# A change to a kernel

A Trainium2 kernel in Tile. Each change is traced through the code before it is run; then its result is given, and at the end why.

## The inputs

From the reference program:

~~~python
D_MODEL = 2048
BATCH = 1
SEQ = 256
DEPTH = 2
CHUNK = 64
EPS = 1e-6
N_EVEN = (DEPTH + 1) // 2
N_ODD = DEPTH // 2
GMLP_BLOCK = 128
A_HEADS = 8
A_HEAD_DIM = D_MODEL // 2 // A_HEADS
D_A = A_HEADS * A_HEAD_DIM
POOL_WINDOWS = (2, 4, 8, 16)
B_GROUPS = len(POOL_WINDOWS)
B_GROUP_DIM = D_MODEL // 2 // B_GROUPS
D_B = B_GROUPS * B_GROUP_DIM
C_HEADS = 16
Q_LORA = 512
KV_LORA = 512
NOPE_DIM = 128
ROPE_DIM = 64
V_DIM = 128
ROPE_THETA = 10000.0
Q_BLOCK = 128
D_FF = -(-8 * D_MODEL // (3 * 256)) * 256
kernel_name = "hybrid_gmlp_pool_mla_stream_trunk"
_drawn_inputs = setup_inputs
def setup_inputs(seed: int = 0) -> dict:
    key = jax.random.key(seed)
    ks = jax.random.split(key, 24)
    f32 = jnp.float32
    def w(k, shape, fan_in):
        return jax.random.normal(k, shape, f32) * (fan_in ** -0.5)
    def gain(k, shape):
        return 1.0 + 0.05 * jax.random.normal(k, shape, f32)
    return {
        'x': jax.random.normal(ks[0], (BATCH, SEQ, D_MODEL), f32),
        'g_mix': gain(ks[1], (DEPTH, D_MODEL)),
        'g_ffn': gain(ks[2], (DEPTH, D_MODEL)),
        'g_final': gain(ks[3], (D_MODEL,)),
        'w_in_ab': w(ks[4], (N_EVEN, D_MODEL, 2 * D_A + D_B), D_MODEL),
        'g_v': gain(ks[5], (N_EVEN, D_A)),
        'w_s': w(ks[6], (N_EVEN, A_HEADS, GMLP_BLOCK, GMLP_BLOCK), GMLP_BLOCK),
        'b_s': 1.0 + 0.1 * jax.random.normal(ks[7], (N_EVEN, A_HEADS, GMLP_BLOCK), f32),
        'w_pool': w(ks[8], (N_EVEN, B_GROUPS, B_GROUP_DIM, B_GROUP_DIM), B_GROUP_DIM),
        'pool_scale': 1.0 + 0.1 * jax.random.normal(ks[9], (N_EVEN, D_B), f32),
        'w_out_ab': w(ks[10], (N_EVEN, D_A + D_B, D_MODEL), D_A + D_B),
        'w_in_c': w(ks[11], (N_ODD, D_MODEL, Q_LORA + KV_LORA + ROPE_DIM), D_MODEL),
        'g_cq': gain(ks[12], (N_ODD, Q_LORA)),
        'g_ckv': gain(ks[13], (N_ODD, KV_LORA)),
        'w_uq': w(ks[14], (N_ODD, Q_LORA, C_HEADS * (NOPE_DIM + ROPE_DIM)), Q_LORA),
        'w_ukv': w(ks[15], (N_ODD, KV_LORA, C_HEADS * (NOPE_DIM + V_DIM)), KV_LORA),
        'w_out_c': w(ks[16], (N_ODD, C_HEADS * V_DIM, D_MODEL), C_HEADS * V_DIM),
        'w_gate': w(ks[17], (DEPTH, D_MODEL, D_FF), D_MODEL),
        'w_up': w(ks[18], (DEPTH, D_MODEL, D_FF), D_MODEL),
        'w_down': w(ks[19], (DEPTH, D_FF, D_MODEL), D_FF),
    }
def setup_inputs(seed=0):
    import zlib
    import numpy as np
    out = dict(_drawn_inputs(seed))
    spreads = {}
    factors = {'g_v': 3.106, 'g_cq': 8.0, 'g_ckv': 6.845}
    for name, (base, spread) in spreads.items():
        noise = np.random.default_rng([zlib.crc32(name.encode()), seed]).standard_normal(out[name].shape)
        drawn = base * np.exp(spread * noise) if base else spread * noise
        out[name] = __import__('jax').numpy.asarray(drawn.astype(out[name].dtype))
    for name, factor in factors.items():
        out[name] = (out[name] * factor).astype(out[name].dtype)
    return out
~~~

## The kernel

This version passes the check below. Parts that the changes do not touch are left out, as marked.

~~~python
from contextlib import ExitStack
import concourse.bass as bass
import concourse.tile as tile
from concourse import mybir
from concourse._compat import with_exitstack
from concourse.masks import make_identity
F32 = mybir.dt.float32
F32R = mybir.dt.float32r
AF = mybir.ActivationFunctionType
ALU = mybir.AluOpType
AX = mybir.AxisListType
P = 128
D = 2048
T = 256
KD = D // P
DFF = 5632
NF = DFF // P
PARTS = (4, 4, 3)
SEVEN = (3, 5, 7)
AHEAD = 2
EPS = 1e-6
NH = 16
SM = (128 + 64) ** -0.5
WIN = (2, 4, 8, 16)
SPLIT = 1024
@with_exitstack
def trunk(ctx: ExitStack, tc: tile.TileContext, a: dict, out: bass.AP):
    nc = tc.nc
    pool = lambda name, bufs, **kw: ctx.enter_context(tc.tile_pool(name=name, bufs=bufs, **kw))
    const = pool("const", 1)
    big = pool("big", 1)
    raws = pool("raws", 3)
    whs = pool("whs", 6)
# ... lines 34 to 36 left out
    ps_mm = pool("ps_mm", 4, space=bass.MemoryType.PSUM)
    ps_sm = pool("ps_sm", 4, space=bass.MemoryType.PSUM)
    def stage(**bufs):
        st = ExitStack()
        return st, *(st.enter_context(tc.tile_pool(name=n, bufs=b)) for n, b in bufs.items())
    def ev(shape, dtype=F32):
        return evs.tile([P, *shape], dtype, name="ev")
    x = big.tile([P, 2, D], F32, name="x")
    xs = big.tile([P, KD, 2 * T], F32R, name="xs")
    pending = []
    gains = const.tile([P, a["gains"].shape[1]], F32, name="gains")
    nc.scalar.dma_start(out=gains, in_=a["gains"])
    rope_c = const.tile([P, T], F32, name="rope_c")
    rope_s = const.tile([P, T], F32, name="rope_s")
    cnt = const.tile([P, 16], F32, name="cnt")
    g_at = {}
    at = 0
# ... lines 54 to 56 left out
    def gain(name, i):
        return gains[:, g_at[name] + i:g_at[name] + i + 1]
    ones = const.tile([P, P], F32, name="ones")
    nc.vector.memset(ones, 1.0)
    ident = const.tile([P, P], F32, name="ident")
    make_identity(nc, ident)
    mhalf = const.tile([P, 2], F32, name="mhalf")
    nc.vector.memset(mhalf, -0.5)
    half = const.tile([P, 2], F32, name="half")
    nc.vector.memset(half, 0.5)
    warm = const.tile([P, 1], F32, name="warm")
    nc.scalar.activation(out=warm, in_=ones[:, 0:1], func=AF.Gelu_apprx_tanh)
    ps = ps_sm.tile([P, 512], F32, name="sm")
    for _ in range(10):
        nc.tensor.matmul(ps[:, :P], lhsT=ones, rhs=ones, start=True, stop=True)
    def split_weights(src, n):
        raw = raws.tile([P, 2 * SPLIT], F32, name="raw")
        nc.sync.dma_start(out=raw[:, :n], in_=src)
        return split_raw(raw, n)
    def split_raw(raw, n, step=SPLIT):
        parts = []
        for o in range(0, n, step):
            m = min(step, n - o)
            wh = whs.tile([P, SPLIT], F32R, name="wh")
            wl = wls.tile([P, SPLIT], F32R, name="wl")
            nc.scalar.activation(out=wh[:, :m], in_=raw[:, o:o + m], func=AF.Copy)
            nc.vector.tensor_tensor(out=wl[:, :m], in0=raw[:, o:o + m], in1=wh[:, :m].bitcast(F32), op=ALU.subtract)
            parts.append((wh, wl, m))
        return parts
    def column(w, nk, moving):
        ps = ps_mm.tile([P, 2 * T], F32, name="mm")
        k = 0
        for o in range(0, nk * P, 2 * SPLIT):
            n = min(2 * SPLIT, nk * P - o)
            for wh, wl, m in split_weights(w[:, o:o + n], n):
                for j in range(m // P):
                    product(ps, wh[:, j * P:(j + 1) * P], wl[:, j * P:(j + 1) * P], moving[:, k, :], k == 0, k == nk - 1)
                    k += 1
                    if k % 4 == 0:
                        next_pending()
        return ps
    def next_pending(n=1):
        for _ in range(min(n, len(pending))):
            pending.pop(0)()
    def product(ps, wh, wl, mv, first, last):
        if last and not first:
            nc.tensor.matmul(ps[:, :T], lhsT=wl, rhs=mv[:, :T], start=False, stop=False)
            nc.tensor.matmul(ps, lhsT=wh, rhs=mv, start=False, stop=True)
        else:
            nc.tensor.matmul(ps, lhsT=wh, rhs=mv, start=first, stop=False)
            nc.tensor.matmul(ps[:, :T], lhsT=wl, rhs=mv[:, :T], start=False, stop=last)
    def short_product(ps, wh, wl, mv, first, last):
        nc.tensor.matmul(ps[:, :T], lhsT=wh, rhs=mv[:, :T], start=first, stop=False)
        nc.tensor.matmul(ps[:, :T], lhsT=wh, rhs=mv[:, T:], start=False, stop=False)
        nc.tensor.matmul(ps[:, :T], lhsT=wl, rhs=mv[:, :T], start=False, stop=last)
    def columns(w, nk, nm, moving):
        per = (2 * SPLIT) // (nk * P)
        for m0 in range(0, nm, per):
            n = min(per, nm - m0)
            parts = split_weights(w[:, m0 * nk * P:(m0 + n) * nk * P], n * nk * P)
            for i in range(n):
                ps = ps_mm.tile([P, 2 * T], F32, name="mm")
# ... lines 119 to 124 left out
    def gather_halves(ps):
        c = ev([T])
        nc.scalar.activation(out=c, in_=ps[:, T:], func=AF.Copy)
        s = ev([T])
        nc.vector.tensor_tensor(out=s, in0=ps[:, :T], in1=c, op=ALU.add)
        return s
    def split_into(dst, src, scale=None):
        if scale is None:
            nc.scalar.activation(out=dst[:, :T], in_=src, func=AF.Copy)
            nc.vector.tensor_tensor(out=dst[:, T:], in0=src, in1=dst[:, :T].bitcast(F32), op=ALU.subtract)
        else:
            nc.scalar.activation(out=dst[:, :T], in_=src, func=AF.Copy, scale=scale)
            nc.vector.scalar_tensor_tensor(out=dst[:, T:], in0=src, scalar=scale, in1=dst[:, :T].bitcast(F32),
                                           op0=ALU.mult, op1=ALU.subtract)
    def add_square(acc, src, first):
        if first:
            nc.scalar.activation(out=acc, in_=src, func=AF.Square)
        else:
            sq = ev([T])
            nc.scalar.activation(out=sq, in_=src, func=AF.Square)
            nc.vector.tensor_tensor(out=acc, in0=acc, in1=sq, op=ALU.add)
    def rstd_of(accs, n):
        ps = ps_sm.tile([P, 512], F32, name="sm")
        for t in range(2):
            for i, acc in enumerate(accs):
                nc.tensor.matmul(ps[:, t:t + 1], lhsT=acc[:, t * P:(t + 1) * P], rhs=ones[:, 0:1], start=i == 0, stop=i == len(accs) - 1)
        v = stat.tile([P, 2], F32, name="rstd_v")
        nc.vector.tensor_scalar(out=v, in0=ps[:, :2], scalar1=1.0 / n, scalar2=EPS, op0=ALU.mult, op1=ALU.add)
        tok = stat.tile([P, 2], F32, name="rtok")
        nc.gpsimd.tensor_tensor(out=tok, in0=v, in1=mhalf, op=ALU.pow)
        return tok
    def spread(tok):
        ps = ps_sm.tile([P, 512], F32, name="sm")
        for t in range(2):
            nc.tensor.matmul(ps[:, t * P:(t + 1) * P], lhsT=tok[:, t:t + 1].broadcast_to([P, P]), rhs=ident, start=True, stop=True)
        return ps[:, :T]
    def kept(ps, scale=1.0):
        r = stat.tile([P, T], F32, name="rstd")
        nc.scalar.activation(out=r, in_=ps, func=AF.Copy, scale=scale)
        return r
    def token_product(ps, hi, lo, wh, wl, first, last):
        nc.tensor.matmul(ps, lhsT=hi, rhs=wh, start=first, stop=False)
        nc.tensor.matmul(ps, lhsT=hi, rhs=wl, start=False, stop=False)
        nc.tensor.matmul(ps, lhsT=lo, rhs=wh, start=False, stop=last)
    def block(parts, i):
        wh, wl, _ = parts[i // 2]
        s = slice(i % 2 * 512, i % 2 * 512 + 512)
        return wh[:, s], wl[:, s]
    def token_halves(nk, moving, evict, chunks):
        held = []
        for t in range(2):
            ps = ps_mm.tile([P, 512], F32, name="mm")
            for k in range(nk):
                if t == 0 and k % 4 == 0:
                    held.append(next(chunks))
                hi = moving[:, k, t * P:(t + 1) * P]
                lo = moving[:, k, T + t * P:T + (t + 1) * P]
                token_product(ps, hi, lo, *block(held[k // 4], k % 4), k == 0, k == nk - 1)
            evict(t, ps)
    def token_major(w, k0, nk, blocks, moving, evict, chunks=None):
        for c in blocks:
            pss = [ps_mm.tile([P, 512], F32, name="mm") for _ in range(2)]
            for i in range(0, nk, 4):
                if chunks is None:
                    parts = split_weights(w[c, :, (k0 + i) * 512:(k0 + i + 4) * 512], 2048)
                else:
                    parts = next(chunks)
                for k in range(i, i + 4):
                    wh, wl = block(parts, k - i)
                    for t in range(2):
                        hi = moving[:, k, t * P:(t + 1) * P]
                        lo = moving[:, k, T + t * P:T + (t + 1) * P]
                        token_product(pss[t], hi, lo, wh, wl, k == 0, k == nk - 1)
                next_pending(2)
            evict(c, pss)
    def turned(src, put):
        pt = ps_sm.tile([P, 512], F32, name="sm")
        for j in range(2):
            for t in range(2):
                o = j * T + t * P
                nc.tensor.transpose(pt[:, o:o + P], src(t, j), ident)
        put(pt)
    def into_trunk(w, k0, nk, moving, g, sums, chunks=None, scaled=None):
        def turn(m, src):
            def put(pt):
                for j in range(2):
                    split_into(xs[:, m + j, :], pt[:, j * T:(j + 1) * T], gain(g, m + j))
            def put_pair(pt):
                xg = ev([2, T])
                for j in range(2):
                    nc.scalar.activation(out=xg[:, j, :], in_=pt[:, j * T:(j + 1) * T], func=AF.Copy, scale=gain(g, m + j))
                seven = m // 2 in SEVEN
                if seven:
                    a11, a21, a12, a22 = xg[:, 0, :P], xg[:, 0, P:], xg[:, 1, :P], xg[:, 1, P:]
                    f = ev([3, P])
                    s1, s2, s4 = (f[:, i, :] for i in range(3))
                    nc.vector.tensor_tensor(out=s1, in0=a21, in1=a22, op=ALU.add)
                    nc.vector.tensor_tensor(out=s2, in0=s1, in1=a11, op=ALU.subtract)
                    nc.vector.tensor_tensor(out=a21, in0=a11, in1=a21, op=ALU.subtract)
                    nc.vector.tensor_tensor(out=s4, in0=a12, in1=s2, op=ALU.subtract)
                nc.scalar.activation(out=xs[:, m:m + 2, :T], in_=xg, func=AF.Copy)
                nc.vector.tensor_tensor(out=xs[:, m:m + 2, T:], in0=xg, in1=xs[:, m:m + 2, :T].bitcast(F32), op=ALU.subtract)
                if not seven:
                    return
                q = scaled["forms"][:, SEVEN.index(m // 2), :, :, :]
                nc.scalar.activation(out=q[:, 0, :, :], in_=f, func=AF.Copy)
                nc.vector.tensor_tensor(out=q[:, 1, :, :], in0=f, in1=q[:, 0, :, :].bitcast(F32), op=ALU.subtract)
            turned(src, put_pair if scaled else put)
        def turn_scaled(c):
            xn = []
            def two(m):
                for t in range(2 if m == 0 else 0):
                    e = ev([512])
                    nc.scalar.activation(out=e, in_=x[:, t, c * 512:(c + 1) * 512], func=AF.Copy, scale=scaled["by"][:, t:t + 1])
                    xn.append(e)
                turn(4 * c + m, lambda t, j: xn[t][:, (m + j) * P:(m + j + 1) * P])
            pending.extend([lambda: two(0), lambda: two(2)])
        def evict(c, pss):
            s = slice(c * 512, (c + 1) * 512)
            for t in range(2):
                nc.vector.tensor_tensor(out=x[:, t, s], in0=pss[t], in1=x[:, t, s], op=ALU.add)
            if g is None:
                return
            for t in range(2):
                sq = ev([512])
                nc.scalar.activation(out=sq, in_=x[:, t, s], func=AF.Square, accum_out=sums[:, t, c:c + 1])
            if g == "final":
                for t in range(2):
                    nc.vector.tensor_tensor(out=x[:, t, s], in0=x[:, t, s], in1=gfin[:, s], op=ALU.mult)
            elif scaled is None:
                for m in (4 * c, 4 * c + 2):
                    pending.append(lambda m=m: turn(m, lambda t, j: x[:, t, (m + j) * P:(m + j + 1) * P]))
            elif c == 2:
                scaled["by"], scaled["back"] = trunk_rstd(sums[:, :, :3], 1536, back=True)
                for b in range(3):
                    turn_scaled(b)
            elif c == 3:
                turn_scaled(3)
        if g != "final":
            token_major(w, k0, nk, range(4), moving, evict, chunks)
            return
        def finish(t, ps):
            s = slice(1536, 2048)
            y = x[:, t, s]
            nc.vector.tensor_tensor(out=y, in0=ps, in1=y, op=ALU.add)
            sq = ev([512])
            nc.scalar.activation(out=sq, in_=y, func=AF.Square, accum_out=sums[:, t, 3:4])
            v = stat.tile([P, 1], F32, name="rstd_s")
            nc.vector.tensor_reduce(out=v, in_=sums[:, t, :], axis=AX.X, op=ALU.add)
            nc.vector.tensor_scalar(out=v, in0=v, scalar1=1.0 / D, scalar2=EPS, op0=ALU.mult, op1=ALU.add)
            r = stat.tile([P, 1], F32, name="rtok")
            nc.gpsimd.tensor_tensor(out=r, in0=v, in1=mhalf[:, 0:1], op=ALU.pow)
            for c in (0, 2, 1, 3):
                z = x[:, t, c * 512:(c + 1) * 512]
                if c < 2:
                    nc.scalar.activation(out=z, in_=z, func=AF.Copy, scale=r)
                elif c == 2:
                    nc.vector.tensor_scalar(out=z, in0=z, scalar1=r, scalar2=None, op0=ALU.mult)
                else:
                    nc.vector.scalar_tensor_tensor(out=z, in0=z, scalar=r, in1=gfin[:, s], op0=ALU.mult, op1=ALU.mult)
                nc.sync.dma_start(out=out[:, t, c * 512:(c + 1) * 512], in_=z)
        token_major(w, k0, nk, range(3), moving, evict, chunks)
        token_halves(nk, moving, finish, chunks)
    def trunk_rstd(sums, n=D, back=False):
        v = stat.tile([P, 2], F32, name="rstd_s")
        nc.vector.tensor_reduce(out=v, in_=sums, axis=AX.X, op=ALU.add)
        nc.vector.tensor_scalar(out=v, in0=v, scalar1=1.0 / n, scalar2=EPS, op0=ALU.mult, op1=ALU.add)
        tok = stat.tile([P, 2], F32, name="rtok")
        nc.gpsimd.tensor_tensor(out=tok, in0=v, in1=mhalf, op=ALU.pow)
        if not back:
            return tok
        inv = stat.tile([P, 2], F32, name="rback")
        nc.gpsimd.tensor_tensor(out=inv, in0=v, in1=half, op=ALU.pow)
        return tok, inv
    def hidden():
        return big.tile([P, KD, 2 * T], F32R, name="hid")
    def forms():
        return big.tile([P, len(SEVEN), 2, 3, P], F32R, name="ckv")
    gfin = None
    def token_sums():
        return stat.tile([P, 2, 4], F32, name="tsum")
    vg = big.tile([P, 2, 1024], F32, name="ckv")
    vss = stat.tile([P, 2, 2], F32, name="vss")
    sums = big.tile([P, 8 + KD, T], F32, name="hid")
    acc, sq, xin = sums[:, :4, :], sums[:, 4:8, :], sums[:, 8:, :]
    pss = [[ps_mm.tile([P, 512], F32, name="mm") for t in range(2)] for c in range(2)]
    for k0 in range(0, KD, 2):
        raw = raws.tile([P, 2 * SPLIT], F32, name="raw")
        if k0 == 0:
            for k in range(2):
                nc.sync.dma_start(out=xin[:, k, :], in_=a["x"][:, k, :])
                for c in range(2 * k, 2 * k + 2):
                    nc.sync.dma_start(out=raw[:, c * 512:(c + 1) * 512], in_=a["w_v0"][0][:, c * 512:(c + 1) * 512])
        else:
            nc.sync.dma_start(out=xin[:, k0:k0 + 2, :], in_=a["x"][:, k0:k0 + 2, :])
            nc.sync.dma_start(out=raw, in_=a["w_v0"][k0 // 2])
        step = SPLIT if k0 else 512
        for k in (k0, k0 + 1):
            split_into(xs[:, k, :], xin[:, k, :], gain("mix0", k))
            parts = split_raw(raw[:, (k - k0) * 1024:(k - k0 + 1) * 1024], 1024, step)
            for c in range(2):
                wh, wl, _ = parts[c * 512 // step]
                s = slice(c * 512 % step, c * 512 % step + 512)
                for t in range(2):
                    hi = xs[:, k, t * P:(t + 1) * P]
                    lo = xs[:, k, T + t * P:T + (t + 1) * P]
                    nc.tensor.matmul(pss[c][t], lhsT=hi, rhs=wh[:, s], start=k == 0, stop=False)
# ... lines 332 to 355 left out
    vv = stat.tile([P, 2], F32, name="vv")
    nc.vector.tensor_tensor(out=vv, in0=vss[:, :, 0], in1=vss[:, :, 1], op=ALU.add)
    nc.vector.tensor_scalar(out=vv, in0=vv, scalar1=1.0 / 1024, scalar2=EPS, op0=ALU.mult, op1=ALU.add)
    vr = stat.tile([P, 2], F32, name="vr")
# ... lines 360 to 362 left out
    PAD = 16
    st, att, qpool = stage(att=1, qpool=2)
    pa = att.tile([P, 2, PAD + T], F32, name="pa")
    pb = att.tile([P, 2, PAD + T], F32, name="pb")
# ... lines 367 to 369 left out
    diff = big.tile([P, 4, 2 * T], F32R, name="sums")
    def pool_group(g, z):
# ... lines 372 to 376 left out
        d = att.tile([P, 2, T], F32, name="dd")
        nc.vector.scalar_tensor_tensor(out=d, in0=cur[:, :, PAD:], scalar=1.0 / win, in1=z[:, :, PAD:], op0=ALU.mult, op1=ALU.subtract)
        h = stat.tile([P, 2, 16], F32, name="head")
# ... lines 380 to 383 left out
    def pool_product(g):
        parts = split_weights(a["w_pool"][:, g * 512:(g + 1) * 512], 512)
        wh, wl, _ = parts[0]
        for i in range(2):
            ps = ps_mm.tile([P, 2 * T], F32, name="mm")
            for k in range(2):
                s = slice((i * 2 + k) * P, (i * 2 + k + 1) * P)
                short_product(ps, wh[:, s], wl[:, s], diff[:, 2 * (g % 2) + k, :], k == 0, k == 1)
            m = 2 * g + i
            split_into(ab[:, 8 + m, :], ps[:, :T], gain("pool", m))
    for g in range(4):
        z = qpool.tile([P, 2, PAD + T], F32, name="qn")
# ... lines 396 to 405 left out
    for m in range(8):
# ... lines 407 to 409 left out
        ps = column(a["w_u0"][m], KD, xs)
# ... lines 411 to 416 left out
        mix = ps_sm.tile([P, 512], F32, name="sm")
# ... lines 418 to 425 left out
    st.close()
    sums, scaled = token_sums(), {"forms": forms()}
    into_trunk(a["w_o0"], 0, KD, ab, "ffn0", sums, scaled=scaled)
    def quad_seven(raw):
        sums = big.tile([P, 2048], F32, name="sums")
        sub = lambda out, p, q: nc.vector.tensor_tensor(out=out, in0=p, in1=q, op=ALU.subtract)
        b = [raw[:, i * 512:(i + 1) * 512] for i in range(4)]
        t1, t3, t2, t4 = (sums[:, i * 512:(i + 1) * 512] for i in range(4))
        sub(sums[:, :1024], raw[:, 512:1536], raw[:, :1024])
        parts = split_raw(raw[:, 1024:], 1024)
        nc.vector.tensor_tensor(out=t2, in0=t3, in1=b[0], op=ALU.add)
        sub(t4, b[3], t2)
        parts += split_raw(sums[:, 1024:], 1024)
        parts += split_raw(raw[:, :512], 512)
        parts += split_raw(sums[:, :1024], 1024)
        return dict(zip(("b22", "b21", "t2", "t4", "b11", "", "t1", "t3"), (block(parts, i) for i in range(8))))
    def quad_eight(raw):
        parts = split_raw(raw, 2048)
        return dict(zip(("b11", "b12", "b22", "b21"), (block(parts, i) for i in range(4))))
    def chunks_of(layer):
        wgu, wd = a[f"w_gu{layer}"], a[f"w_d{layer}"]
        todo = []
        at = 0
        for n in PARTS:
            for c in range(at, at + n):
                for j in range(KD // 2):
                    todo.append((wgu[c, j], quad_seven if j in SEVEN else quad_eight))
            for c in range(4):
                for i in range(0, 4 * n, 4):
                    todo.append((wd[c, :, (4 * at + i) * 512:(4 * at + i + 4) * 512], lambda raw: split_raw(raw, 2048)))
            at += n
        ready = []
        for n in range(len(todo)):
            while len(ready) <= AHEAD and todo:
                src, split = todo.pop(0)
                raw = raws.tile([P, 2 * SPLIT], F32, name="raw")
                nc.sync.dma_start(out=raw, in_=src)
                ready.append(split(raw))
            yield ready.pop(0)
    def feed_forward(layer, sums, scaled, g_next):
        chunks = chunks_of(layer)
        forms = scaled["forms"]
        f = None
        after = token_sums()
        at = 0
        st, hds = stage(hds=2)
        copy = lambda ps: (e := ev([512]), nc.scalar.activation(out=e, in_=ps, func=AF.Copy))[0]
        add = lambda out, p, q: nc.vector.tensor_tensor(out=out, in0=p, in1=q, op=ALU.add)
        for part, n in enumerate(PARTS):
            hid = hidden()
            for c in range(n):
                c11, c12, c21, c22 = (ps_mm.tile([P, 512], F32, name="mm") for _ in range(4))
                open_ = set()
                def sum_into(ps, left, right, last):
                    token_product(ps, *left, *right, id(ps) not in open_, last)
                    open_.add(id(ps))
                for j in range(KD // 2):
                    w = next(chunks)
                    lasting = j == KD // 2 - 1
                    x11, x21, x12, x22 = ((xs[:, k, t * P:(t + 1) * P], xs[:, k, T + t * P:T + (t + 1) * P])
                                          for k in (2 * j, 2 * j + 1) for t in range(2))
                    if j not in SEVEN:
                        for xk, bg, bu in (((x11, x21), "b11", "b12"), ((x12, x22), "b21", "b22")):
                            for x_t, pg, pu in ((xk[0], c11, c12), (xk[1], c21, c22)):
                                sum_into(pg, x_t, w[bg], False)
                                sum_into(pu, x_t, w[bu], pu is c22 and xk[0] is x12 and j == max(set(range(KD // 2)) - set(SEVEN)))
                    else:
                        if j == SEVEN[0]:
                            p1, p6, p5, p7 = (ps_sm.tile([P, 512], F32, name="sm") for _ in range(4))
                        q = forms[:, SEVEN.index(j)]
                        s1, s2, s4 = ((q[:, 0, i, :], q[:, 1, i, :]) for i in range(3))
                        sum_into(c11, x12, w["b21"], lasting)
                        sum_into(c12, s4, w["b22"], lasting)
                        sum_into(c21, x22, w["t4"], lasting)
                        sum_into(p1, x11, w["b11"], lasting)
                        sum_into(p6, s2, w["t2"], lasting)
                        sum_into(p5, s1, w["t1"], lasting)
                        sum_into(p7, x21, w["t3"], lasting)
                    if j in (1, 2):
                        next_pending(2)
                    if j == KD // 2 - 2:
                        e22 = copy(c22)
                if f is None:
                    f = stat.tile([P, 2], F32, name="factor")
                    nc.vector.tensor_tensor(out=f, in0=trunk_rstd(sums), in1=scaled["back"], op=ALU.mult)
                e11, e12, e21, u2 = copy(c11), copy(c12), copy(c21), copy(p6)
                u4 = ev([512])
                add(e11, p1, e11)
                add(u2, p1, u2)
                add(u4, p5, u2)
                add(u2, p7, u2)
                add(e21, u2, e21)
                add(u2, p5, u2)
                add(e12, u4, e12)
                add(e22, u2, e22)
                hd = []
                for t, (g, u) in enumerate(((e11, e12), (e21, e22))):
                    nc.scalar.activation(out=g, in_=g, func=AF.Silu, scale=f[:, t:t + 1])
                    h = hds.tile([P, 512], F32, name="hd")
                    nc.vector.scalar_tensor_tensor(out=h, in0=u, scalar=f[:, t:t + 1], in1=g, op0=ALU.mult, op1=ALU.mult)
                    hd.append(h)
                for m in (0, 2):
                    def put(pt, hid=hid, m=4 * c + m):
                        pair = hid[:, m:m + 2, :]
                        src = pt.rearrange("p (j t) -> p j t", j=2)
                        nc.scalar.activation(out=pair[:, :, :T], in_=src, func=AF.Copy)
                        nc.vector.tensor_tensor(out=pair[:, :, T:], in0=src, in1=pair[:, :, :T].bitcast(F32), op=ALU.subtract)
                    pending.append(lambda m=m, hd=hd, put=put: turned(lambda t, j: hd[t][:, (m + j) * P:(m + j + 1) * P], put))
            final = part == len(PARTS) - 1
            if final and g_next == "final":
                nonlocal gfin
                gfin = big.tile([P, D], F32, name="sums")
                nc.scalar.dma_start(out=gfin, in_=a["g_final"].broadcast_to([P, D]))
            into_trunk(None, 0, 4 * n, hid, g_next if final else None, after, chunks)
            at += n
        st.close()
        return after
    sums = feed_forward(0, sums, scaled, "mix1")
    def rotated(s):
        y = ev([T])
        for f, t in ((slice(0, 64), slice(64, 128)), (slice(64, 128), slice(0, 64))):
            nc.vector.tensor_tensor(out=y[t], in0=s[f], in1=rope_s[f], op=ALU.mult)
        u = ev([T])
        nc.vector.tensor_tensor(out=u, in0=s, in1=rope_c, op=ALU.mult)
        return u, y
    os_ = hidden()
    cq = big.tile([P, 4, 2 * T], F32R, name="sums")
    ckv = big.tile([P, 4, 2 * T], F32R, name="ckv")
    st, att, qpool = stage(att=1, qpool=2)
    kz = att.tile([P, 2, T], F32, name="dd")
    nc.vector.memset(kz, 0.0)
    acc_kv = att.tile([P, T], F32, name="pa")
    rx = None
    for m in range(4):
        ps = column(a["w_ckv"][m], KD, xs)
# ... lines 561 to 576 left out
    acc_q = att.tile([P, T], F32, name="pb")
    for m in range(4):
        ps = column(a["w_cq"][m], KD, xs)
# ... lines 580 to 587 left out
    kv = big.tile([P, 2 * NH * T], F32, name="xs")
    kn = kv[:, :NH * T].rearrange("p (h t) -> p h t", h=NH)
    vt = kv[:, NH * T:].rearrange("p (t c) -> p t c", t=2)
    for m, ps in columns(a["w_kn"], 4, NH, ckv):
# ... lines 592 to 594 left out
        if m == 3:
            rqs = kept(spread(tok), SM)
    def evict_v1(c, pss):
        for t in range(2):
            nc.scalar.activation(out=vt[:, t, c * 512:(c + 1) * 512], in_=pss[t], func=AF.Copy, scale=rkv_tok[:, t:t + 1])
    token_major(a["w_v1"], 0, 4, range(4), ckv, evict_v1)
    def scores(h, qn, qr):
        ps = ps_sm.tile([P, 512], F32, name="sm")
# ... lines 603 to 609 left out
        mx = stat.tile([P, 2], F32, name="mx")
        nc.vector.tensor_reduce(out=mx[:, 0:1], in_=ps[:, 0:P], axis=AX.X, op=ALU.max, negate=True)
        nc.vector.tensor_reduce(out=mx[:, 1:2], in_=ps[:, P:P + T], axis=AX.X, op=ALU.max, negate=True)
        pr = att.tile([P, 384], F32, name=("pa", "pb")[h % 2])
        sm = stat.tile([P, 2], F32, name="sm")
        nc.scalar.activation(out=pr[:, 0:P], in_=ps[:, 0:P], func=AF.Exp, bias=mx[:, 0:1], accum_out=sm[:, 0:1])
        nc.scalar.activation(out=pr[:, P:384], in_=ps[:, P:384], func=AF.Exp, bias=mx[:, 1:2], accum_out=sm[:, 1:2])
        rs = stat.tile([P, 2], F32, name="rsum")
# ... lines 618 to 621 left out
    def transposed(pr):
        pt = ps_sm.tile([P, 512], F32, name="sm")
        for i in range(3):
            nc.tensor.transpose(pt[:, i * P:(i + 1) * P], pr[:, i * P:(i + 1) * P], ident)
        prt = ev([384])
        nc.scalar.activation(out=prt, in_=pt[:, :384], func=AF.Copy)
        return prt
    def values(h, prt):
        o = ps_sm.tile([P, 512], F32, name="sm")
        nc.tensor.matmul(o[:, :T], lhsT=vt[:, 0, h * P:(h + 1) * P], rhs=prt[:, 0:T], start=True, stop=False)
        nc.tensor.matmul(o[:, P:T], lhsT=vt[:, 1, h * P:(h + 1) * P], rhs=prt[:, T:384], start=False, stop=True)
        split_into(os_[:, h, :], o[:, :T])
    q_tiles = columns(a["w_q"], 4, 24, cq)
    queries, probs = {}, {}
    for p in range(10):
        if p < 8:
            qn = qpool.tile([P, 2, T], F32, name="qn")
            qr = qpool.tile([P, T], F32, name="qr")
# ... lines 640 to 658 left out
    sums, scaled = token_sums(), {"forms": forms()}
    xs = big.tile([P, KD, 2 * T], F32R, name="xs")
    into_trunk(a["w_o1"], 0, KD, os_, "ffn1", sums, scaled=scaled)
    feed_forward(1, sums, scaled, "final")
GAINS = [("mix0", 16), ("mix1", 16), ("ffn0", 16), ("ffn1", 16), ("v", 8), ("pool", 8), ("cq", 4), ("ckv", 4)]
def _laid_out(i):
    import numpy as np
    def tiles(w):
        k, m = w.shape
        return np.ascontiguousarray(w.reshape(k // P, P, m // P, P).transpose(2, 1, 0, 3))
    def rows(w):
        return np.ascontiguousarray(tiles(w).transpose(1, 0, 2, 3).reshape(P, -1))
    def wide(w):
        k, m = w.shape
        return np.ascontiguousarray(w.reshape(k // P, P, m // 512, 512).transpose(2, 1, 0, 3).reshape(m // 512, P, -1))
    def flat(t):
        return t.reshape(t.shape[0], P, -1)
    def gain(v):
        return v.reshape(-1, P).T
    o = {}
    o["x"] = np.ascontiguousarray(i["x"][0].T.reshape(KD, P, T).transpose(1, 0, 2))
    parts = {"mix0": i["g_mix"][0], "mix1": i["g_mix"][1], "ffn0": i["g_ffn"][0], "ffn1": i["g_ffn"][1],
             "v": i["g_v"][0], "pool": i["pool_scale"][0], "cq": i["g_cq"][0], "ckv": i["g_ckv"][0]}
# ... lines 682 to 693 left out
    o["w_kr"] = flat(tiles(np.concatenate([w[:, 1024:1056]] * 2 + [w[:, 1056:]] * 2, axis=1)))[0]
    w = i["w_uq"][0].reshape(512, NH, 192)
    cols = []
    for p in range(8):
        cols += [w[:, 2 * p, :128], w[:, 2 * p + 1, :128], *(w[:, h, f:f + 32] for f in (128, 160) for h in (2 * p, 2 * p + 1))]
    o["w_q"] = rows(np.concatenate(cols, axis=1))
    w = i["w_ukv"][0].reshape(512, NH, 256)
    o["w_kn"] = rows(w[:, :, :128].reshape(512, -1))
    o["w_v1"] = wide(w[:, :, 128:].reshape(512, -1))
    o["w_o1"] = wide(i["w_out_c"][0])
    for l in range(2):
        g, u = (i[n][l].reshape(KD // 2, 2, P, DFF // 512, 512) for n in ("w_gate", "w_up"))
        o[f"w_gu{l}"] = np.ascontiguousarray(np.stack([g[:, 0], u[:, 0], u[:, 1], g[:, 1]]).transpose(3, 1, 2, 0, 4)).reshape(DFF // 512, KD // 2, P, -1)
        o[f"w_d{l}"] = wide(i["w_down"][l])
    t = np.arange(T, dtype=np.float32)
    inv = np.float32(10000.0) ** (-np.arange(0, 64, 2, dtype=np.float32) / np.float32(64))
    ang = (t[:, None] * inv[None, :]).astype(np.float32).T
    o["rope_c"] = np.ascontiguousarray(np.tile(np.cos(ang), (4, 1)))
    o["rope_s"] = np.ascontiguousarray(np.concatenate([np.sin(ang)] * 2 + [-np.sin(ang)] * 2))
    o["cnt"] = np.ascontiguousarray(np.broadcast_to(1.0 / np.arange(1, 17, dtype=np.float32), (P, 16)))
    return o
def kernel(**inputs):
    import numpy as np
    import concourse.bacc as bacc
    from concourse.bass_utils import run_bass_kernel_spmd
    laid = _laid_out({k: np.asarray(v) for k, v in inputs.items()})
    nc = bacc.Bacc("TRN2", target_bir_lowering=False, num_devices=1)
    arrays, args = {}, {}
    for name, v in laid.items():
        arrays[f"in_{name}"] = v
        args[name] = nc.dram_tensor(f"in_{name}", v.shape, mybir.dt.from_np(v.dtype), kind="ExternalInput").ap()
    out = nc.dram_tensor("out_0", (P, 2, D), F32, kind="ExternalOutput").ap()
# ... lines 726 to 731 left out
~~~

## The check

Each version is built for the chip and then run in the instruction-level simulator with its race detector on. The run must end, and the outputs must be finite and agree with the reference within bounds. A version can fail by a data race, a semaphore race, a deadlock, NaN or inf, wrong values, a read of memory that it has not written, or a refusal by the build. The simulator fills memory that was never written with NaN and refuses most reads of bytes that still belong to an earlier tile. Tile gives a tile its slot at its first write; tiles of one tag take their slots in the order in which the code first writes them, while other ready work may be reordered; a deadlock over slots is found when the kernel is built. The race detector takes semaphore waits and drains, with what follows from them, as order. Queue order serves between TensorE's matmuls and transposes, except in the row-tile case below; on another engine it does not order a compute instruction's write after an earlier compute instruction's read, whatever the distance. It also counts as data races, when nothing orders them, two engines on one PSUM bank and 32-partition quadrant, reads included; two matmuls from different row tiles of one tiling mode into one bank and quadrant; and two Pool instructions in which different Q7 cores both read or both write the same 16 partitions, the cores being counted from each operand's start partition. A wait on an engine's compute instruction covers its earlier compute instructions. Most reads of SBUF or PSUM bytes last written under another tensor's name are refused, padding included.

## Change 1, to the kernel above

~~~diff
--- before.py
+++ after.py
@@ -17,6 +17,7 @@
 NF = DFF // P
 PARTS = (4, 4, 3)
 SEVEN = (3, 5, 7)
+SEVEN_DOWN = {4: (3, 5), 3: (3,)}
 AHEAD = 2
 EPS = 1e-6
 NH = 16
@@ -197,6 +198,8 @@
                         token_product(pss[t], hi, lo, wh, wl, k == 0, k == nk - 1)
                 next_pending(2)
             evict(c, pss)
+    copy = lambda ps: (e := ev([512]), nc.scalar.activation(out=e, in_=ps, func=AF.Copy))[0]
+    add = lambda out, p, q: nc.vector.tensor_tensor(out=out, in0=p, in1=q, op=ALU.add)
     def turned(src, put):
         pt = ps_sm.tile([P, 512], F32, name="sm")
         for j in range(2):
@@ -204,7 +207,21 @@
                 o = j * T + t * P
                 nc.tensor.transpose(pt[:, o:o + P], src(t, j), ident)
         put(pt)
-    def into_trunk(w, k0, nk, moving, g, sums, chunks=None, scaled=None):
+    def split_pair(dst, src, q=None):
+        if q is not None:
+            a11, a21, a12, a22 = src[:, 0, :P], src[:, 0, P:], src[:, 1, :P], src[:, 1, P:]
+            f = ev([3, P])
+            s1, s2, s4 = (f[:, i, :] for i in range(3))
+            nc.vector.tensor_tensor(out=s1, in0=a21, in1=a22, op=ALU.add)
+            nc.vector.tensor_tensor(out=s2, in0=s1, in1=a11, op=ALU.subtract)
+            nc.vector.tensor_tensor(out=a21, in0=a11, in1=a21, op=ALU.subtract)
+            nc.vector.tensor_tensor(out=s4, in0=a12, in1=s2, op=ALU.subtract)
+        nc.scalar.activation(out=dst[:, :, :T], in_=src, func=AF.Copy)
+        nc.vector.tensor_tensor(out=dst[:, :, T:], in0=src, in1=dst[:, :, :T].bitcast(F32), op=ALU.subtract)
+        if q is not None:
+            nc.scalar.activation(out=q[:, 0], in_=f, func=AF.Copy)
+            nc.vector.tensor_tensor(out=q[:, 1], in0=f, in1=q[:, 0].bitcast(F32), op=ALU.subtract)
+    def into_trunk(w, k0, nk, moving, g, sums, chunks=None, scaled=None, pairs=None, pair_into=None):
         def turn(m, src):
             def put(pt):
                 for j in range(2):
@@ -213,22 +230,7 @@
                 xg = ev([2, T])
                 for j in range(2):
                     nc.scalar.activation(out=xg[:, j, :], in_=pt[:, j * T:(j + 1) * T], func=AF.Copy, scale=gain(g, m + j))
-                seven = m // 2 in SEVEN
-                if seven:
-                    a11, a21, a12, a22 = xg[:, 0, :P], xg[:, 0, P:], xg[:, 1, :P], xg[:, 1, P:]
-                    f = ev([3, P])
-                    s1, s2, s4 = (f[:, i, :] for i in range(3))
-                    nc.vector.tensor_tensor(out=s1, in0=a21, in1=a22, op=ALU.add)
-                    nc.vector.tensor_tensor(out=s2, in0=s1, in1=a11, op=ALU.subtract)
-                    nc.vector.tensor_tensor(out=a21, in0=a11, in1=a21, op=ALU.subtract)
-                    nc.vector.tensor_tensor(out=s4, in0=a12, in1=s2, op=ALU.subtract)
-                nc.scalar.activation(out=xs[:, m:m + 2, :T], in_=xg, func=AF.Copy)
-                nc.vector.tensor_tensor(out=xs[:, m:m + 2, T:], in0=xg, in1=xs[:, m:m + 2, :T].bitcast(F32), op=ALU.subtract)
-                if not seven:
-                    return
-                q = scaled["forms"][:, SEVEN.index(m // 2), :, :, :]
-                nc.scalar.activation(out=q[:, 0, :, :], in_=f, func=AF.Copy)
-                nc.vector.tensor_tensor(out=q[:, 1, :, :], in0=f, in1=q[:, 0, :, :].bitcast(F32), op=ALU.subtract)
+                split_pair(xs[:, m:m + 2, :], xg, scaled["forms"][:, SEVEN.index(m // 2)] if m // 2 in SEVEN else None)
             turned(src, put_pair if scaled else put)
         def turn_scaled(c):
             xn = []
@@ -242,7 +244,7 @@
         def evict(c, pss):
             s = slice(c * 512, (c + 1) * 512)
             for t in range(2):
-                nc.vector.tensor_tensor(out=x[:, t, s], in0=pss[t], in1=x[:, t, s], op=ALU.add)
+                add(x[:, t, s], pss[t], x[:, t, s])
             if g is None:
                 return
             for t in range(2):
@@ -260,8 +262,12 @@
                     turn_scaled(b)
             elif c == 3:
                 turn_scaled(3)
+        if pairs is not None:
+            for b in pairs:
+                pair_into(2 * b, evict)
+        blocks = range(4) if pairs is None else range(2 * len(pairs), 4)
         if g != "final":
-            token_major(w, k0, nk, range(4), moving, evict, chunks)
+            token_major(w, k0, nk, blocks, moving, evict, chunks)
             return
         def finish(t, ps):
             s = slice(1536, 2048)
@@ -283,7 +289,7 @@
                 else:
                     nc.vector.scalar_tensor_tensor(out=z, in0=z, scalar=r, in1=gfin[:, s], op0=ALU.mult, op1=ALU.mult)
                 nc.sync.dma_start(out=out[:, t, c * 512:(c + 1) * 512], in_=z)
-        token_major(w, k0, nk, range(3), moving, evict, chunks)
+        token_major(w, k0, nk, blocks[:-1], moving, evict, chunks)
         token_halves(nk, moving, finish, chunks)
     def trunk_rstd(sums, n=D, back=False):
         v = stat.tile([P, 2], F32, name="rstd_s")
@@ -310,11 +316,12 @@
     pss = [[ps_mm.tile([P, 512], F32, name="mm") for t in range(2)] for c in range(2)]
     for k0 in range(0, KD, 2):
         raw = raws.tile([P, 2 * SPLIT], F32, name="raw")
-        if k0 == 0:
+        if k0 <= 2:
+            n = 512 if k0 == 0 else 1024
             for k in range(2):
-                nc.sync.dma_start(out=xin[:, k, :], in_=a["x"][:, k, :])
-                for c in range(2 * k, 2 * k + 2):
-                    nc.sync.dma_start(out=raw[:, c * 512:(c + 1) * 512], in_=a["w_v0"][0][:, c * 512:(c + 1) * 512])
+                nc.sync.dma_start(out=xin[:, k0 + k, :], in_=a["x"][:, k0 + k, :])
+                for o in range(k * 1024, (k + 1) * 1024, n):
+                    nc.sync.dma_start(out=raw[:, o:o + n], in_=a["w_v0"][k0 // 2][:, o:o + n])
         else:
             nc.sync.dma_start(out=xin[:, k0:k0 + 2, :], in_=a["x"][:, k0:k0 + 2, :])
             nc.sync.dma_start(out=raw, in_=a["w_v0"][k0 // 2])
@@ -443,16 +450,19 @@
         parts = split_raw(raw, 2048)
         return dict(zip(("b11", "b12", "b22", "b21"), (block(parts, i) for i in range(4))))
     def chunks_of(layer):
-        wgu, wd = a[f"w_gu{layer}"], a[f"w_d{layer}"]
+        wgu, wd, we = (a[f"{n}{layer}"] for n in ("w_gu", "w_d", "w_e"))
+        quad = lambda j, seven: quad_seven if j in seven else quad_eight
+        whole = lambda raw: split_raw(raw, 2 * SPLIT)
         todo = []
         at = 0
         for n in PARTS:
             for c in range(at, at + n):
-                for j in range(KD // 2):
-                    todo.append((wgu[c, j], quad_seven if j in SEVEN else quad_eight))
-            for c in range(4):
-                for i in range(0, 4 * n, 4):
-                    todo.append((wd[c, :, (4 * at + i) * 512:(4 * at + i + 4) * 512], lambda raw: split_raw(raw, 2048)))
+                todo += [(wgu[c, j], quad(j, SEVEN)) for j in range(KD // 2)]
+            last = at + n == sum(PARTS)
+            for b in range(1 if last else 2):
+                todo += [(wd[b, 2 * at + j], quad(j, SEVEN_DOWN[n])) for j in range(2 * n)]
+            if last:
+                todo += [(we[c, :, i * 512:(i + 4) * 512], whole) for c in range(2) for i in range(0, 4 * n, 4)]
             at += n
         ready = []
         for n in range(len(todo)):
@@ -462,53 +472,62 @@
                 nc.sync.dma_start(out=raw, in_=src)
                 ready.append(split(raw))
             yield ready.pop(0)
+    def quads(n, seven, left, forms, chunks, between):
+        cs = [ps_mm.tile([P, 512], F32, name="mm") for _ in range(4)]
+        c11, c12, c21, c22 = cs
+        ps = None
+        open_ = set()
+        def sum_into(ps, l, r, last):
+            token_product(ps, *l, *r, id(ps) not in open_, last)
+            open_.add(id(ps))
+        for j in range(n):
+            w = next(chunks)
+            lasting = j == n - 1
+            x11, x21, x12, x22 = ((left[:, k, t * P:(t + 1) * P], left[:, k, T + t * P:T + (t + 1) * P])
+                                  for k in (2 * j, 2 * j + 1) for t in range(2))
+            if j in seven:
+                if j == seven[0]:
+                    ps = [ps_sm.tile([P, 512], F32, name="sm") for _ in range(4)]
+                p1, p6, p5, p7 = ps
+                q = forms[:, seven.index(j)]
+                s1, s2, s4 = ((q[:, 0, i, :], q[:, 1, i, :]) for i in range(3))
+                sum_into(c11, x12, w["b21"], lasting)
+                sum_into(c12, s4, w["b22"], lasting)
+                sum_into(c21, x22, w["t4"], lasting)
+                for p, l, r in ((p1, x11, "b11"), (p6, s2, "t2"), (p5, s1, "t1"), (p7, x21, "t3")):
+                    sum_into(p, l, w[r], j == seven[-1])
+            else:
+                terms = [(c, x_t, w[b]) for xk, bs in (((x11, x21), ("b11", "b12")), ((x12, x22), ("b21", "b22")))
+                         for c, x_t, b in ((c11, xk[0], bs[0]), (c12, xk[0], bs[1]), (c21, xk[1], bs[0]), (c22, xk[1], bs[1]))]
+                if lasting:
+                    terms = [terms[i + h] for i in range(4) for h in (0, 4)]
+                final = {id(c): i for i, (c, *_) in enumerate(terms)}
+                eight_last = j == max(set(range(n)) - set(seven))
+                for i, (c, l, r) in enumerate(terms):
+                    sum_into(c, l, r, i == final[id(c)] and (lasting or (c is c22 and eight_last)))
+            if j in (1, 2):
+                next_pending(2)
+            between(j, cs, ps)
+        return cs, ps
     def feed_forward(layer, sums, scaled, g_next):
         chunks = chunks_of(layer)
-        forms = scaled["forms"]
         f = None
         after = token_sums()
         at = 0
         st, hds = stage(hds=2)
-        copy = lambda ps: (e := ev([512]), nc.scalar.activation(out=e, in_=ps, func=AF.Copy))[0]
-        add = lambda out, p, q: nc.vector.tensor_tensor(out=out, in0=p, in1=q, op=ALU.add)
         for part, n in enumerate(PARTS):
             hid = hidden()
+            seven_d = SEVEN_DOWN[n]
+            hforms = hds.tile([P, 2, 2, 3, P], F32R, name="hforms", bufs=1)
             for c in range(n):
-                c11, c12, c21, c22 = (ps_mm.tile([P, 512], F32, name="mm") for _ in range(4))
-                open_ = set()
-                def sum_into(ps, left, right, last):
-                    token_product(ps, *left, *right, id(ps) not in open_, last)
-                    open_.add(id(ps))
-                for j in range(KD // 2):
-                    w = next(chunks)
-                    lasting = j == KD // 2 - 1
-                    x11, x21, x12, x22 = ((xs[:, k, t * P:(t + 1) * P], xs[:, k, T + t * P:T + (t + 1) * P])
-                                          for k in (2 * j, 2 * j + 1) for t in range(2))
-                    if j not in SEVEN:
-                        for xk, bg, bu in (((x11, x21), "b11", "b12"), ((x12, x22), "b21", "b22")):
-                            for x_t, pg, pu in ((xk[0], c11, c12), (xk[1], c21, c22)):
-                                sum_into(pg, x_t, w[bg], False)
-                                sum_into(pu, x_t, w[bu], pu is c22 and xk[0] is x12 and j == max(set(range(KD // 2)) - set(SEVEN)))
-                    else:
-                        if j == SEVEN[0]:
-                            p1, p6, p5, p7 = (ps_sm.tile([P, 512], F32, name="sm") for _ in range(4))
-                        q = forms[:, SEVEN.index(j)]
-                        s1, s2, s4 = ((q[:, 0, i, :], q[:, 1, i, :]) for i in range(3))
-                        sum_into(c11, x12, w["b21"], lasting)
-                        sum_into(c12, s4, w["b22"], lasting)
-                        sum_into(c21, x22, w["t4"], lasting)
-                        sum_into(p1, x11, w["b11"], lasting)
-                        sum_into(p6, s2, w["t2"], lasting)
-                        sum_into(p5, s1, w["t1"], lasting)
-                        sum_into(p7, x21, w["t3"], lasting)
-                    if j in (1, 2):
-                        next_pending(2)
-                    if j == KD // 2 - 2:
-                        e22 = copy(c22)
+                e22 = []
+                cs, (p1, p6, p5, p7) = quads(KD // 2, SEVEN, xs, scaled["forms"], chunks,
+                                             lambda j, cs, ps: e22.append(copy(cs[3])) if j == KD // 2 - 2 else None)
                 if f is None:
                     f = stat.tile([P, 2], F32, name="factor")
                     nc.vector.tensor_tensor(out=f, in0=trunk_rstd(sums), in1=scaled["back"], op=ALU.mult)
-                e11, e12, e21, u2 = copy(c11), copy(c12), copy(c21), copy(p6)
+                e22, = e22
+                e11, e12, e21, u2 = *(copy(p) for p in cs[:3]), copy(p6)
                 u4 = ev([512])
                 add(e11, p1, e11)
                 add(u2, p1, u2)
@@ -525,18 +544,41 @@
                     nc.vector.scalar_tensor_tensor(out=h, in0=u, scalar=f[:, t:t + 1], in1=g, op0=ALU.mult, op1=ALU.mult)
                     hd.append(h)
                 for m in (0, 2):
-                    def put(pt, hid=hid, m=4 * c + m):
+                    def put(pt, hid=hid, hforms=hforms, seven_d=seven_d, m=4 * c + m):
                         pair = hid[:, m:m + 2, :]
                         src = pt.rearrange("p (j t) -> p j t", j=2)
-                        nc.scalar.activation(out=pair[:, :, :T], in_=src, func=AF.Copy)
-                        nc.vector.tensor_tensor(out=pair[:, :, T:], in0=src, in1=pair[:, :, :T].bitcast(F32), op=ALU.subtract)
+                        if m // 2 in seven_d:
+                            hg = ev([2, T])
+                            nc.scalar.activation(out=hg, in_=src, func=AF.Copy)
+                            split_pair(pair, hg, hforms[:, seven_d.index(m // 2)])
+                        else:
+                            split_pair(pair, src)
                     pending.append(lambda m=m, hd=hd, put=put: turned(lambda t, j: hd[t][:, (m + j) * P:(m + j + 1) * P], put))
             final = part == len(PARTS) - 1
             if final and g_next == "final":
                 nonlocal gfin
                 gfin = big.tile([P, D], F32, name="sums")
                 nc.scalar.dma_start(out=gfin, in_=a["g_final"].broadcast_to([P, D]))
-            into_trunk(None, 0, 4 * n, hid, g_next if final else None, after, chunks)
+            def pair_into(c, evict, hid=hid, hforms=hforms, seven_d=seven_d):
+                s0, s1 = slice(c * 512, (c + 1) * 512), slice((c + 1) * 512, (c + 2) * 512)
+                def between(j, cs, ps):
+                    if j != seven_d[-1]:
+                        return
+                    p1, p6, p5, p7 = ps
+                    u2 = copy(p6)
+                    u4 = ev([512])
+                    add(x[:, 0, s0], p1, x[:, 0, s0])
+                    add(u2, p1, u2)
+                    add(u4, p5, u2)
+                    add(u2, p7, u2)
+                    add(x[:, 1, s0], x[:, 1, s0], u2)
+                    add(u2, p5, u2)
+                    add(x[:, 0, s1], x[:, 0, s1], u4)
+                    add(x[:, 1, s1], x[:, 1, s1], u2)
+                (c11, c12, c21, c22), _ = quads(2 * n, seven_d, hid, hforms, chunks, between)
+                evict(c, (c11, c21))
+                evict(c + 1, (c12, c22))
+            into_trunk(None, 0, 4 * n, hid, g_next if final else None, after, chunks, pairs=range(1 if final else 2), pair_into=pair_into)
             at += n
         st.close()
         return after
@@ -704,7 +746,10 @@
     for l in range(2):
         g, u = (i[n][l].reshape(KD // 2, 2, P, DFF // 512, 512) for n in ("w_gate", "w_up"))
         o[f"w_gu{l}"] = np.ascontiguousarray(np.stack([g[:, 0], u[:, 0], u[:, 1], g[:, 1]]).transpose(3, 1, 2, 0, 4)).reshape(DFF // 512, KD // 2, P, -1)
-        o[f"w_d{l}"] = wide(i["w_down"][l])
+        w = i["w_down"][l].reshape(NF // 2, 2, P, 2, 2, 512)
+        o[f"w_d{l}"] = np.ascontiguousarray(np.stack([w[:, 0, :, :, 0], w[:, 0, :, :, 1], w[:, 1, :, :, 1], w[:, 1, :, :, 0]]
+                                                     ).transpose(3, 1, 2, 0, 4)).reshape(2, NF // 2, P, -1)
+        o[f"w_e{l}"] = wide(i["w_down"][l][-PARTS[-1] * 512:, 1024:])
     t = np.arange(T, dtype=np.float32)
     inv = np.float32(10000.0) ** (-np.arange(0, 64, 2, dtype=np.float32) / np.float32(64))
     ang = (t[:, None] * inv[None, :]).astype(np.float32).T
~~~

### Trace

1. The hunks, in order.
 - `SEVEN_DOWN = {4: (3, 5), 3: (3,)}` is a new table, used per part.
 - `copy` and `add` move up to the trunk body. `split_pair` is factored out; it uses tag `ev` and destination `q`.
 - `into_trunk` gains `pairs` and `pair_into`. Its `blocks` becomes `range(2 * len(pairs), 4)`, and the final call uses `blocks[:-1]`.
 - The prologue loads of `x` and `w_v0` for `k0 == 2` are cut in two.
 - `chunks_of` issues down-projection quads from `w_d`, then plain chunks from `w_e` in the last part.
 - `quads` is factored out, with PSUM tags `mm` (4) and `sm` (4). `feed_forward` adds `hforms`, 2*2*3*128*4 = 6144 B per partition in pool `hds`.
 - `put` fills `hforms`; `pair_into` is new. `_laid_out` gets new `w_d` and `w_e`.

2. Prologue. For `k0 == 2`, n = 1024. At k = 0 the loop gives o = 0 only, and at k = 1 it gives o = 1024 only. Together they fill all 2048 columns of `raw`, and `xin[:, 2]` and `xin[:, 3]` are both written. For `k0 == 0`, n = 512 gives the former four pieces. Every byte still has a writer under the same names.

3. Does `split_pair` keep the old order? s1 = a21 + a22, s2 = s1 - a11, a21 becomes a11 - a21, and s4 = a12 - s2; then the high and low splits of `src`, then of `f`. This is the old body. Without `q` it may read PSUM through `pt`: ScalarE and VectorE both may read PSUM, and the writes go to SBUF. With `q` the in-place edit falls on `hg`, an SBUF copy. The operands are legal.

4. `quads` on gate/up (n = 8, seven 3, 5, 7). j = 0 opens all four `c` tiles. j = 3 takes the `sm` tiles, after the pops at j = 1, 2. At j = 6 `eight_last` closes `c22` at its second term, and `between` copies it. j = 7 closes `c11`, `c12`, `c21` and the four products. This matches the removed loop.

5. `quads` on down. For n = 4: 8 trips, seven (3, 5); the products close at j = 5, where `between` reads them; j = 7 closes the four `c` tiles, with the terms interleaved so that each has its last second. For n = 3: 6 trips, seven (3,); the products close and are read at j = 3, and the `c` tiles close at j = 5. The sums p1, p1+p6+p5, p1+p6+p7, and that plus p5 go to `x[0,s0]`, `x[0,s1]`, `x[1,s0]`, `x[1,s1]`, as in the gate code. `evict(c, (c11, c21))` then adds by token half. The accumulation closes correctly.

6. Are `hid` and `hforms` written before they are read? The last c leaves two pending items. They are popped after j = 1 of the down quads and fill m = 12..15 (j = 6, 7) for n = 4, or m = 8..11 (j = 4, 5) for n = 3. The seven pairs at m = 6 and m = 10 come from c = 1 and c = 2. For n = 4 both are popped during later gate quads. For n = 3 only m = 6 counts, popped during c = 2. `next_pending(2)` at j = 1 comes early enough.

7. Weights. `w` reshapes to (22, 2, P, 2, 2, 512). The stack order is b11, b12, b22, b21, and the transposed shape is (2, 22, P, 4, 512). Index `wd[b, 2 * at + j]` has at = 0, 4, 8, so the last index is 16 + 5 = 21, in bounds. `w_e` is `wide` of [1536, 1024], that is (2, P, 6144); i = 0, 4, 8 ends at 6144. In the last part each of two blocks takes three chunks, from `token_major` or `token_halves`. The counts agree.

8. Space. The stage now holds 4 KiB of `hd` plus 6 KiB of `hforms`, 10240 B. The attention stage's visible tags `dd` 2048, `pa` and `pb` 1536 each, `qn` 2 x 2048 and `qr` 2 x 1024 come to 11264 B, in a stage at the same nesting depth. Growth inside `hds` therefore need not raise the peak. The full total cannot be formed, because the `evs`, `wls` and `stat` pools are left out.

9. Tag `sums` of pool `big` has one slot. Who writes it, and when? `quad_seven` opens with `sums = big.tile([P, 2048], F32, name="sums")`, written by `sub(sums[:, :1024], ...)`. In the last part of layer 1, `gfin = big.tile([P, D], F32, name="sums")` is first written by the `nc.scalar.dma_start` ahead of `into_trunk`. Before the change all down chunks were plain `split_raw`, so no `quad_seven` followed `gfin`.

10. Does the look-ahead pull the new `quad_seven` in front of `gfin`? `while len(ready) <= AHEAD` fills to three entries and then pops one, so after the last gate chunk only down j = 0 and j = 1 are split. Down j = 2 is split at the `next(chunks)` for j = 0, and down j = 3 at the one for j = 1. Both calls are inside `pair_into`, after the `gfin` DMA. With `SEVEN_DOWN[3] = (3,)`, j = 3 is a `quad_seven`. Its `sums` tile is thus first written after `gfin` in code order.

11. Can `gfin` give up the slot before that? Its reads are `in1=gfin[:, s]` in `evict` for blocks 0, 1, 2 and `in1=gfin[:, s]` in `finish`. `evict(0)` reads `c11` after `quads` has run j = 0..5, and j = 3 needs `w["t2"]`, `w["t4"]`, `w["t1"]`, `w["t3"]`, all made from the `sums` scratch. `finish` comes later still and consumes chunks queued behind. So the scratch waits for the release of `gfin`, the release waits for `evict` and `finish`, and those wait for the scratch. Tags keep code order at first write, so reordering cannot swap the two. The cycle is closed.

12. Is layer 0 free of this? There `g_next` is `"mix1"`, no `gfin` is made, and each scratch is released by its own splits. The cycle is in layer 1 only.

13. A further question: do the plain blocks of the last part read a true `hid`? `put` for m = 6 passes `hg` through `split_pair` with `q`, so `hid[:, 6, P:T]` and its low half hold a11 - a21. The pair quads want that, but `token_major` and `token_halves` over blocks 2 and 3 use `moving[:, k, t * P:...]` at k = 6, t = 1 as plain a21. No line restores it. Tokens 128..255 in columns 1024..2047 would be wrong in both layers, by one of 44 k-blocks' worth of (a11 - 2*a21).

14. Weighing. Two faults stand. The altered `hid` pair gives wrong numbers, but only in a kernel that runs. The single `sums` slot held by `gfin` makes a slot cycle on every schedule, which the build finds before any value is computed. The forecast is a deadlock over tag `sums` in the final part of layer 1.

Verdict before the run: it deadlocks (chance of passing: 2 in 100).

### Result

The version deadlocked.

~~~text
DeadlockException: Deadlock detected!
Tile sums_15647 (needed by I-15648, InstTensorTensor from kernel.py::438) is waiting for a slot of tag 'sums' (without tag= or offset=, a tile's tag is its name) of pool 'big' (bufs=1); all of that tag's slots are held by sums_15605.
Tile raw_15785 (needed by I-15786, InstDMACopy from kernel.py::472) is waiting for a slot of tag 'raw' (without tag= or offset=, a tile's tag is its name) of pool 'raws' (bufs=3); all of that tag's slots are held by raw_15645, raw_15705, raw_15739.
If the tiles on a line above must be live at the same time, raise bufs= for their tag or give some of them another tag.
  line 771, in kernel: with tile.TileContext(nc) as tc:
~~~

## Trying a fix

Steps 9 to 11 found it: `sums_15647`, the scratch written at line 438, waits for `sums_15605`, which is `gfin`; the three held `raw` slots follow. `gfin` needs a slot no later scratch claims. Step 13's altered `hid` half must also be restored before the plain blocks.

~~~diff
--- before.py
+++ after.py
@@ -558,5 +558,5 @@
             if final and g_next == "final":
                 nonlocal gfin
-                gfin = big.tile([P, D], F32, name="sums")
+                gfin = big.tile([P, D], F32, name="ckv")
                 nc.scalar.dma_start(out=gfin, in_=a["g_final"].broadcast_to([P, D]))
             def pair_into(c, evict, hid=hid, hforms=hforms, seven_d=seven_d):
@@ -577,4 +577,12 @@
                     add(x[:, 1, s1], x[:, 1, s1], u2)
                 (c11, c12, c21, c22), _ = quads(2 * n, seven_d, hid, hforms, chunks, between)
+                if final:
+                    for j in seven_d:
+                        h = hid[:, 2 * j, :]
+                        r = ev([T])
+                        add(r, h[:, :T].bitcast(F32), h[:, T:].bitcast(F32))
+                        nc.vector.tensor_tensor(out=r[:, P:], in0=r[:, :P], in1=r[:, P:], op=ALU.subtract)
+                        nc.scalar.activation(out=h[:, P:T], in_=r[:, P:], func=AF.Copy)
+                        nc.vector.tensor_tensor(out=h[:, T + P:], in0=r[:, P:], in1=h[:, P:T].bitcast(F32), op=ALU.subtract)
                 evict(c, (c11, c21))
                 evict(c + 1, (c12, c22))
~~~

Layer 1's `forms` tile holds `ckv` until its last gate quad, and nothing claims that tag after `gfin`, whose 8192 B fit in its 9216 B. The scratch then takes `sums` freely. Once the pair quads have read `hid`, a11 - (a11 - a21) returns a21 up to rounding before blocks 2 and 3. The restore takes one more `ev` slot, whose count is left out. The remaining risks are a space limit or another slot cycle that the first hid. Chance of passing: 85 in 100.

The patched version passed the check.

The run confirms that the patched version builds and passes; it was not run on a chip. The patch cures both faults: the scratch keeps `sums` and the plain blocks get a21 back, up to rounding. Among the waits it adds are these: the load of `gfin` waits for layer 1's last gate products, and in blocks 2 and 3 the reads of `hid` at k = 6 for tokens 128..255 wait for the restore. No run tested the restore alone. The a21 form could instead be kept apart in `split_pair`.

## Why change 1 failed

A slot is freed only by its holder's last use, and tiles of one tag take it in the code's order of first write, by the check's rule. Where the tag has one slot, a holder whose last use needs a later tile of that tag can never leave. Before the change, the chunks behind `gfin` were plain and asked for no scratch.

A second rule, which did not decide this run: an operand overwritten for one product gives the altered value to every later reader that expects the plain one, unless it is restored first.

On a chip. The build stops while the instructions are being ordered, so no program exists and nothing reaches a chip.

The trace in hindsight. Steps 9 to 11 decided the result and hold. The look-ahead count recomputes: three entries filled, one popped, so down j = 3 is split at the call for j = 1. The space doubt of step 8 rested on left-out pools; the patched version, with the same `hforms`, fits. Step 13's overwritten `hid[:, 6, P:T]` was there in the code, but the deadlock kept it from running. The patched version restores it, so its wrong values were never shown by a run.

To carry over. When a change adds a tile under a tag, list every tile of that tag in the code's order of first write, count look-ahead in, and ask whether the last use of the tile whose slot it must take needs anything made from the new tile.
